# A change to a kernel

A Trainium2 kernel in raw Bass. Each change is traced through the code before it is run; then its result is given, and at the end why.

## The inputs

From the reference program:

~~~python
D_MODEL = 1024
BATCH = 1
SEQ = 256
DEPTH = 1
DEC_BATCH = 8
DEC_SEQ = 1
PAST_LEN = 256
PAGE_SIZE = 128
H_A = 4
DK_A = 128
DV_A = 128
W_A = H_A * DV_A
HGRN_CHUNK = 64
H_B = 4
DK_B = 64
DV_B = 2 * DK_B
QK_B = H_B * 2 * DK_B
W_B = H_B * DV_B
Q_BLOCK = 128
NEG_INF = -1e30
N_EXPERTS = 32
TOP_K = 4
D_FF = D_MODEL
SWIGLU_LIMIT = 7.0
SWIGLU_ALPHA = 1.702
MOE_BLOCK = 128
EPS = 1e-6
IN_SPLITS = (W_A, 2 * W_A, 3 * W_A, 4 * W_A, 4 * W_A + QK_B, 4 * W_A + 2 * QK_B,
             4 * W_A + 2 * QK_B + W_B, 4 * W_A + 2 * QK_B + W_B + D_MODEL)
D_IN = 4 * W_A + 2 * QK_B + W_B + 2 * D_MODEL
kernel_name = 'hgrn2_diffattn_moe_decoder_step'
~~~

The reference program's inputs, by name, type and shape:

~~~text
x_prompt: float32 [1, 256, 1024]
x_sample: float32 [8, 1, 1024]
cache_k: float32 [1, 20, 128, 4, 128]
cache_v: float32 [1, 20, 128, 4, 128]
state_hgrn: float32 [1, 8, 4, 128, 128]
page_table: int32 [8, 2]
c_prompt: float32 [1, 1024]
c_sample: float32 [8, 1024]
w_mod: float32 [1, 1024, 6144]
b_mod: float32 [1, 6144]
g_pre_mix: float32 [1, 1024]
g_post_mix: float32 [1, 1024]
g_pre_ffn: float32 [1, 1024]
g_post_ffn: float32 [1, 1024]
w_in: float32 [1, 1024, 5632]
hgrn_lb: float32 [2, 512]
g_hgrn: float32 [1, 4, 128]
lam_q1: float32 [1, 64]
lam_k1: float32 [1, 64]
lam_q2: float32 [1, 64]
lam_k2: float32 [1, 64]
g_subln: float32 [1, 128]
w_proj_a: float32 [1, 512, 1024]
w_proj_b: float32 [1, 512, 1024]
w_out: float32 [1, 1024, 1024]
w_router: float32 [1, 1024, 32]
b_router: float32 [1, 32]
w_gate_up: float32 [1, 32, 1024, 2048]
b_gate_up: float32 [1, 32, 2048]
w_down: float32 [1, 32, 1024, 1024]
b_down: float32 [1, 32, 1024]
~~~

## The kernel

This version passes the check below. Parts that the changes do not touch are left out, as marked.

~~~python
# ... lines 1 to 3 stand in the diff
import concourse.bass as bass
from concourse import mybir
F32 = mybir.dt.float32
BF16 = mybir.dt.bfloat16
I32 = mybir.dt.int32
U32 = mybir.dt.uint32
ALU = mybir.AluOpType
ACT = mybir.ActivationFunctionType
AX = mybir.AxisListType.X
P = 128
D = 1024
KC = D // P
TP = 256
NS = 8
T = TP + NS
NCH = 3
# ... lines 20 to 27 left out
E = 32
TOPK = 4
M = 32
MAXB = E + T * TOPK // M + 1
LIMIT = 7.0
ALPHA = 1.702
SIG_MAX = 1.0 / (1.0 + math.exp(-ALPHA * LIMIT))
EPS = 1e-6
LAM_INIT = 0.2
# ... lines 37 to 46 stand in the diff
                ("sbias", PAST + 1), ("pair", 32), ("selt", NS), ("maps", 2), ("lamc", 2), ("valid", 2)]
CONST = {}
_at = 0
for _n, _w in CONST_WIDTHS:
    CONST[_n] = (_at, _w)
    _at += _w
NCONST = _at
def constants():
    c = np.zeros((P, NCONST), np.float32)
    def put(name, a):
        at, w = CONST[name]
        c[: a.shape[0], at:at + w] = a
    p = np.arange(P)
    put("ident", np.eye(P))
    put("ones", np.ones((P, P)))
# ... lines 62 to 92 left out
UNITS = [("sc", i) for i in range(4)]
_mods = [("mod", g, k) for g in (1, 2) for k in range(KC)]
MODS_AFTER = 4 * [0] + 4 * [1] + 6 * [2] + 8 * [0]
for _i, _u in enumerate(IN_ORDER):
    for _half in range(2):
        UNITS.append(("in", _u, _half))
        _n = MODS_AFTER[2 * _i + _half]
# ... lines 100 to 103 left out
AUX_ORDER = ["vt"] + [f"xt{k}" for k in range(KC)] + """
# ... lines 105 to 108 left out
AUX_ORDER += "lp sm0 lc sm1 xs rt2 xa0 xa1 l0 rt0 xb0 xb1 l1 rt1".split()
CHUNKS = [2, 0, 1]
AUX = {n: i for i, n in enumerate(AUX_ORDER)}
PROJ_ORDER = [n for u in IN_ORDER for n in IN_NAMES[u]]
PROJ = {n: i for i, n in enumerate(PROJ_ORDER)}
NPROJ = len(PROJ_ORDER)
def build(nc, a, o):
    ctx = ExitStack()
    with ctx:
        def sb(name, shape, dt=F32):
            return ctx.enter_context(nc.sbuf_tensor(name, shape, dt))
        sems = {}
        def S(name):
# ... lines 122 to 128 stand in the diff
        at = 12 * SLOT
        for n, w in (("x", NCH * D), ("gates", 2 * KC * T), ("agT", H * T), ("va", 2 * W), ("vb", 2 * W), ("vas", W),
                     ("vbs", W), ("lamv", 256), ("cT", KC * 32), ("vrows", P), ("VTs", 72), ("VT", P)):
            low[n] = big[:, at:at + w]
            at += w
        assert at <= 9 * UNIT, at
        x = low["x"].rearrange("p (c d) -> p c d", c=NCH)
# ... lines 136 to 141 left out
        lamv = low["lamv"].rearrange("p (i n) -> p i n", i=4)
        cT = low["cT"].rearrange("p (k r) -> p k r", k=KC)
# ... lines 144 to 153 stand in the diff
        tok = sb("tok", [P, W])
        biases = sb("biases", [96, 2 * D], BF16)
        sel = sb("sel", [96, E], BF16)
        zeros = sb("zeros", [96, P], BF16)
        small = sb("small", [P, 672])
        A1 = sb("A1", [P, KC, 9])
        SH1 = sb("SH1", [P, KC, 9])
        A2 = sb("A2", [P, KC, 9])
        SH2 = sb("SH2", [P, KC, 9])
        tab = sb("tab", [1, E + 2], I32)
        used_tab = sb("used_tab", [1, E], I32)
        pgt = sb("pgt", [1, NS * NPG], I32)
# ... lines 166 to 169 left out
        def C(name, rows=P):
            at, w = CONST[name]
# ... lines 172 to 182 left out
        at = base + 4096 + H * T
        KT_ = late[:, at:at + H * T].rearrange("p (h t) -> p h t", h=H)
        ET_rows = late_tile(6, 2 * W).rearrange("p (c n) -> p c n", c=2)
        pa_tile = [late[:, base + 4096:base + 4096 + SLOT].rearrange("p (h n) -> p h n", h=H),
# ... lines 187 to 216 left out
        sh_pieces = late[:, 0:4 * SLOT].rearrange("p (i k n) -> p i k n", i=4, k=2)
# ... lines 218 to 222 left out
        wr = sb("wr", [P, KC, E])
# ... lines 224 to 238 left out
        at = 0
        for n, w in (("ssq", 3), ("rs", 3), ("lb", 12), ("omlb", 4), ("lam", 8), ("egl", 16), ("nm", 16),
                     ("l", 16), ("r", 16), ("snm", 1), ("sl", 1), ("sr", 1), ("top", 24), ("idx", 24),
                     ("idf", 24), ("ge", 12), ("gs", 3), ("gr", 3), ("g", 12), ("grel", 12),
                     ("nb", 32), ("incl", 32), ("cmp", 32), ("first", NCH), ("y2", 6), ("vaT", 32), ("vbT", 32),
                     ("osa", 32), ("osb", 32), ("gsl", 1), ("coef", 1), ("s2", 6), ("rs2", 3), ("lcon", 2 * E)):
            sm[n] = (at, w)
            at += w
        assert at <= 672, at
        def sv(n, lo=0, hi=None, rows=P, r0=0):
            s, w = sm[n]
            return small[r0:rows, s + lo:s + (w if hi is None else hi)]
        mo = {}
# ... lines 252 to 266 stand in the diff
        mask = cst[:, dead + 896:dead + 992].rearrange("p (c e) -> p c e", c=NCH)
        lg = cst[:, dead + 992:dead + 1088].rearrange("p (c e) -> p c e", c=NCH)
        picked = cst[:, dead + 1088:dead + 1472].rearrange("p (c k e) -> p c k e", c=NCH, k=TOPK)
        place = mo["Pm"].rearrange("p (c e) -> p c e", c=NCH)
        mo["eqG"] = cst[:, dead + 1088:dead + 1472]
        mo["Pg"] = cst[:, dead + 512:dead + 608]
        x1_last = modf[:, 0:D]
        squares = cst[:, dead:dead + 512]
        ffn_scale = [(0, 768, attf), (768, D, C("sbias")[:, 0:256])]
# ... lines 276 to 282 stand in the diff
            return tile[32 * j + 32 - NS:32 * j + 32, :].rearrange("t (u w) -> t u w", u=4)
        def own_cols_of(rows, j):
            return rows.rearrange("t (u g w) -> t g u w", u=4, g=4)[:, j]
        def x1_of(c):
            return x1_last if c == 1 else G[:, 1, :]
# ... lines 288 to 305 stand in the diff
            return PB[5 + (AUX[name] + 1) % 3]
        rows_of = [P, P, NS]
        def after_unit(n):
            u = UNITS[n]
            if u[0] == "mod":
# ... lines 311 to 313 left out
            if u[0] == "in" and u[1] == FIRST:
                return "aux_full", AUX["r4"] + 1
# ... lines 316 to 324 left out
        @block.sync
# ... lines 326 to 345 stand in the diff
                sp.dma_start(dst, src).then_inc(S("small_loaded"), 16)
            sp.dma_start(x[:, 0:2, :], a["x_prompt"][0].rearrange("(c p) d -> p c d", p=P)).then_inc(S("x_loaded"), 16)
            for n, u in enumerate(UNITS):
                if n >= 4:
                    sem, value = after_unit(n - 4)
                    sp.wait_ge(S(sem), value)
# ... lines 352 to 354 left out
                if u[0] == "mod":
                    src = wmod[:, u[2], u[1] * 2048:(u[1] + 1) * 2048]
                elif u[0] == "sc":
                    src = wmod[:, 2 * u[1]:2 * u[1] + 2, D:2 * D]
                    dst = dst.rearrange("p (k n) -> p k n", k=2)
                elif u[0] == "in":
                    src = win[:, :, u[1] * 512 + u[2] * 256:u[1] * 512 + (u[2] + 1) * 256]
                    dst = dst.rearrange("p (k n) -> p k n", k=KC)
                elif u[0] == "pb":
# ... lines 364 to 368 left out
                    dst = dst.rearrange("p (k n) -> p k n", k=2)
# ... lines 370 to 376 stand in the diff
                    load_unit(0)
                    sp.wait_ge(S("out_stored"), 32)
                    sp.wait_ge(S("oa_gated"), 1)
                    load_unit(8)
            sp.wait_ge(S("merge_full"), 2 * KC)
            sp.wait_ge(S("st_stored"), 16)
            for h in range(2):
                sp.wait_ge(S(f"s0_{h}_stored"), 32)
            for n in range(1, 4):
                load_unit(n)
            sp.wait_ge(S("merge_free"), 2 * KC)
            load_unit(7)
            load_unit(6)
            sp.wait_ge(S("wo_half_used"), 1)
            load_unit(4)
            sp.wait_ge(S("yo_full"), 5)
            load_unit(5)
            sp.wait_ge(S("x_spilled"), 16 * 5)
            sp.wait_ge(S("h2_ready"), 2)
# ... lines 396 to 416 stand in the diff
                cols = slice(j * 256, (j + 1) * 256)
                sp.dma_start(x1r[32 * j:32 * j + NS, 2, 0:256], x_spill[TP:T, cols]).then_inc(S("x1_back"), 16)
                sp.dma_start(g2r[32 * j:32 * j + NS, 1, 0:256], g_rows[1, 1:9, cols]).then_inc(S("g2_loaded"), 16)
            for j in range(2):
                sp.wait_ge(S("final_ready"), 3)
                sp.dma_start(o[1][:, 0, j * 256:(j + 1) * 256], outr[32 * j:32 * j + NS, 2, 0:256]
                             ).then_inc(S("samples_stored"), 16)
            sp.wait_ge(S("samples_stored"), 64)
        @block.gpsimd
        def _(pool):
            pool.dma_start(pgt[0:1, :], a["page_table"].rearrange("(a b) n -> a (b n)", a=1)).then_inc(S("pg_loaded"), 16)
            pool.dma_start(mod[0:4, 0, :].rearrange("j (s n) -> j s n", s=2),
# ... lines 429 to 435 stand in the diff
                pool.dma_start(mod[32 * j:32 * j + 9, 1:3, :], src).then_inc(S("bmod_loaded"), 16)
            for i, n in enumerate(("lam_q1", "lam_k1", "lam_q2", "lam_k2")):
                pool.dma_start(lamv[:, i, :], bass.AP(a[n].tensor, 0, [[0, P], [1, 64]])).then_inc(S("lam_loaded"), 16)
            pool.dma_start(bias_f[:, 0:2 * D], a["b_gate_up"][0]).then_inc(S("bias_loaded"), 16)
            for j in range(4):
                g = a["g_post_mix"] if j < 2 else a["g_post_ffn"]
                src = bass.AP(g.tensor, (j % 2) * 512, [[0, 32], [1, 512]])
                pool.dma_start(gpost[32 * j:32 * j + 32, :], src).then_inc(S("gpost_loaded"), 16)
            for j in range(2):
                src = bass.AP(a["g_pre_ffn"].tensor, j * 512, [[0, 32], [1, 512]])
                pool.dma_start(gpre[32 * j:32 * j + 32, :], src).then_inc(S("gpost_loaded"), 16)
            pool.dma_start(wr[:, :, :], a["w_router"][0].rearrange("(k p) e -> p k e", p=P)).then_inc(S("wr_loaded"), 16)
# ... lines 448 to 451 left out
            def pages(b, dst, cache, sem):
                for g in range(NPG):
                    page = pool.value_load(pgt[0:1, b * NPG + g:b * NPG + g + 1], min_val=0,
                                           max_val=a["cache_k"].shape[1] - 1)
# ... lines 456 to 488 left out
            for which, (g, first) in enumerate(((1, 0), (2, 2), (1, 2), (2, 0))):
                for i in range(2):
                    j = first + i
                    pool.dma_start(g_rows[which, :, i * 512:(i + 1) * 512],
                                   mod[32 * j:32 * j + 9, g, :]).then_inc(S("rows_stored"), 16)
# ... lines 494 to 499 left out
            pool.memset(wide[:, 2 * D:3 * D], 0.0).then_inc(S("zeroed"), 1)
# ... lines 501 to 517 left out
            for j in range(4):
                pool.dma_start(own_cols_of(x_spill[TP:T, :], j), own_rows(sx1, j)).then_inc(S("x_spilled"), 16)
            pool.wait_ge(S("x1_half"), 2)
            pool.dma_start(x_spill[0:P, :], x1_of(0)).then_inc(S("x_spilled"), 16)
            pool.wait_ge(S("x1_half"), 4)
            pool.dma_start(x_spill[P:TP, :], x1_last).then_inc(S("last_spilled"), 16)
# ... lines 524 to 531 stand in the diff
                                   ).then_inc(S("bdown_loaded"), 16)
        @block.tensor
        def _(pe):
            def begin(name):
                if AUX[name] >= 3:
                    pe.wait_ge(S("aux_free"), AUX[name] - 2)
                return aux(name)
            def full(mm):
                mm.then_inc(S("aux_full"), 1)
            def unit(*key):
                n = UNIT_AT[key]
                pe.wait_ge(S(f"piece{n % 4}_landed"), 16 * (n // 4 + 1))
# ... lines 544 to 553 left out
            def first_bias(bank, kind):
                pe.wait_ge(S("bmod_loaded"), 16)
                for j in range(4):
                    pe.matmul(bank[32 * j:32 * j + 32, 0:256], ident[0:4, j:j + 1].to_broadcast([4, 32]),
                              mod[0:4, 0, kind * 256:(kind + 1) * 256], start=True, stop=False,
# ... lines 559 to 562 left out
            def first_mods(bank, i, kind):
                if i == 0 and kind == 0:
                    first_bias(bank, kind)
# ... lines 566 to 572 stand in the diff
                        mm = pe.matmul(bank[32 * j:32 * j + 32, 0:256], cT[:, 2 * i + k, :], w[:, k, j * 256:(j + 1) * 256],
                                       start=False, stop=(i == 3 and k == 1))
# ... lines 575 to 581 left out
            def first_cols(name, kind):
                pe.wait_ge(S("mod_free" if kind == 0 else "sc_rows"), 1)
                bank = begin(name)
                for q in range(2):
                    mm = tr(bank[:, q * P:(q + 1) * P], mod[:, 0, kind * 256 + q * P:kind * 256 + (q + 1) * P])
# ... lines 587 to 739 left out
            def outer(pair, b):
                banks = [begin(f"ou{2 * pair + i}{b}") for i in range(2)]
                pe.wait_ge(S("aux_free"), AUX["kks"] + 1)
# ... lines 743 to 767 left out
            def out_b(h):
                bank = begin(f"ob{h}")
                pe.wait_ge(S("aux_free"), AUX[f"pt{h}"] + 1)
# ... lines 771 to 819 left out
            def logit_const_parts():
                bank = begin("lp")
                pe.wait_ge(S("wr_loaded"), 32)
                pe.wait_ge(S("aux_free"), AUX["mt1"] + 1)
# ... lines 824 to 868 left out
            def branch(name, src, first):
                for s in range(KC):
                    if first + s == 2:
                        head_sums("a", ETf)
# ... lines 873 to 879 stand in the diff
                        pe.wait_ge(S("merge_free"), i - 3)
# ... lines 881 to 888 left out
            branch("pa", OA, KC)
# ... lines 890 to 912 left out
            def samples_T():
                bank = begin("xs")
                pe.wait_ge(S("h2_ready"), 1)
# ... lines 916 to 918 left out
            def sample_logits():
# ... lines 920 to 922 left out
                for q in range(2):
                    for j in range(4):
                        at = (4 * q + j) * E
# ... lines 926 to 975 left out
            cols = [GU[:, c * E:(c + 1) * E] for c in range(NCH)]
# ... lines 977 to 982 left out
                pe.matmul(cols[c], C("ones", 32), mask[0:32, 2, :], start=True, stop=False, tile_position=(0, 0))
# ... lines 984 to 991 left out
            pe.matmul(sums, C("ones", 32), mask[0:32, 2, :], start=True, stop=False, tile_position=(0, 0))
# ... lines 993 to 995 left out
            pe.matmul(cols[1], C("tri"), mask[:, 1, :], start=False, stop=True).then_inc(S("counts_full"), 1)
            pe.matmul(sums, C("ones"), mask[:, 1, :], start=False, stop=True).then_inc(S("counts_full"), 1)
            def down_biases():
                pe.wait_ge(S("bdown_loaded"), 16 * 8)
                pe.wait_ge(S("gate_T_ready"), 1)
                for c in range(2):
                    for half in range(2):
                        for j in range(4):
                            rows = slice(32 * j, 32 * j + 32)
                            pe.matmul(acc(c, half)[rows, :], gate_T[rows, c * E:(c + 1) * E], b_down[half][rows, :],
                                      start=False, stop=False, tile_position=(32 * j, 32 * j))
                for j in range(4):
                    rows = slice(32 * j, 32 * j + 32)
# ... lines 1009 to 1011 left out
            def groups(row):
                return row.rearrange("p (t u h j c) -> p t j h u c", t=2, u=2, h=2, j=2)
            def gather():
# ... lines 1015 to 1019 left out
                for j in range(4):
                    rows = slice(32 * j, 32 * j + 32)
# ... lines 1022 to 1025 left out
            def scatter_prompt(last, chunks=(0, 1)):
                for c in chunks:
                    for half in range(2):
                        rows = slice(64 * half + 32 * c, 64 * half + 32 * c + 32)
# ... lines 1030 to 1032 left out
            def scatter_samples(last):
                for j in range(4):
                    rows = slice(32 * j, 32 * j + 32)
                    mm = pe.matmul(ACC2[32 * j:32 * j + NS, 0:256], mo["PgT"][rows, TP:T],
                                   mo["y"][rows, (j % 2) * 256:(j % 2 + 1) * 256], start=False, stop=last,
                                   tile_position=(32 * j, 32 * j))
                mm.then_inc(S("scattered"), 1)
            def gates_T():
                for c in range(2):
                    for j in range(4):
                        pe.matmul(GU[32 * j:32 * j + 32, c * P:(c + 1) * P], mo["Pg"][:, c * M:(c + 1) * M],
                                  ident, start=True, stop=True, tile_position=(0, 32 * j))
                for j in range(4):
                    mm = pe.matmul(GU[32 * j:32 * j + 32, TP:T], mo["Pg"][0:32, 2 * M:3 * M], C("selt", 32),
                                   start=True, stop=True, tile_position=(0, 32 * j))
                mm.then_inc(S("gates_turned"), 1)
            def gate_up(e, b):
                    pe.wait_ge(S("xT_ready"), b + 1)
                    pe.wait_ge(S("pgT_ready"), b + 1)
# ... lines 1052 to 1065 stand in the diff
                    pe.wait_ge(S("y_ready"), b + 1)
                    gather()
                    scatter_prompt(False)
                    scatter_samples(False)
                    pe.wait_ge(S("pg_ready"), b + 1)
                    pe.wait_ge(S("gu_free"), b + 1)
# ... lines 1072 to 1092 stand in the diff
            pe.wait_ge(S("h2_ready"), NCH)
            gather()
            pe.wait_ge(S("aux_free"), AUX["rt1"] + 1)
# ... lines 1096 to 1119 left out
            for j in range(4):
                rows = slice(64 * (j // 2), 64 * (j // 2) + 64)
# ... lines 1122 to 1125 left out
            for c in range(2):
                for half in range(2):
                    rows = slice(64 * half, 64 * half + 64)
# ... lines 1129 to 1136 left out
        def _(act):
# ... lines 1138 to 1162 left out
            for k in range(KC):
                act.wait_ge(S("aux_full"), AUX[f"xt{k}"] + 1)
                act.wait_ge(S("aux_free"), AUX[f"xt{k}"])
# ... lines 1166 to 1175 left out
            def prompt_exp(h, m):
                i = 2 * h + m
                act.wait_ge(S("s_ready"), i + 1)
                for q, (lo, hi) in enumerate(((0, P), (P, 3 * P))):
# ... lines 1180 to 1182 left out
            def take_rows(name, dst):
                for c in range(2):
                    do(act.activation(dst[:, c, :], bank(f"{name}{c}")[:, :], ACT.Copy), "proj_free")
                if name == "va":
                    act.wait_ge(S("aux_full"), AUX["vbT"] + 1)
                do(act.activation(tok[:, :], bank(f"{name}s")[:, :], ACT.Copy), "proj_free")
# ... lines 1189 to 1195 stand in the diff
            act.wait_ge(S("lam_dots"), 1)
            do(act.activation(sv("lam", 2, 4), sv("lam", 0, 2), ACT.Exp), "lam_exp")
# ... lines 1198 to 1235 left out
            act.wait_ge(S("aux_free"), AUX["ob3"] + 1)
# ... lines 1237 to 1249 left out
            act.wait_ge(S("aux_free"), AUX["na0"])
            for i in range(3):
                act.wait_ge(S("aux_full"), AUX[f"na{i}"] + 1)
# ... lines 1253 to 1260 left out
            def x1_square(c, i):
                act.wait_ge(S("x1_half"), 2 * c + i + 1)
                cols = slice(i * 512, (i + 1) * 512)
                do(act.activation(squares[:, :], x1_of(c)[:, cols], ACT.Square,
                                  accum_out=sv("s2", 2 * c + i, 2 * c + i + 1)), "squares_ready")
            def sum_root(name, c, at):
                act.wait_ge(S("squares_summed"), at)
                do(act.activation(sv(name, c, c + 1), sv(name, c, c + 1), ACT.Sqrt, scale=1.0 / D,
                                  bias=eps[:, :]), "roots_ready")
            def group_root(name, bank):
                act.wait_ge(S("aux_full"), AUX[bank] + 1)
                act.wait_ge(S("aux_free"), AUX[bank])
                do(act.activation(sv(name, 2, 3), aux(bank)[:, 0:1], ACT.Sqrt, scale=1.0 / D, bias=eps[:, :]), "samples_act")
                act.nop().then_inc(S("aux_free"), 1)
            def x1T_copy(c, i, name):
                act.wait_ge(S("aux_full"), AUX[name] + 1)
                act.wait_ge(S("aux_free"), AUX[name])
# ... lines 1278 to 1280 left out
            def parts_copy(c):
                act.wait_ge(S("aux_full"), AUX[f"l{c}"] + 1)
                act.wait_ge(S("aux_free"), AUX[f"l{c}"])
# ... lines 1284 to 1287 left out
            act.wait_ge(S("aux_full"), AUX["lp"] + 1)
            act.wait_ge(S("aux_free"), AUX["lp"])
# ... lines 1290 to 1297 left out
            act.wait_ge(S("aux_full"), AUX["xs"] + 1)
# ... lines 1299 to 1316 left out
            x1T_copy(1, 1, "xb1")
            parts_copy(1)
            act.wait_ge(S("P_ready"), 1)
            do(act.activation(places.rearrange("p c e -> p (c e)"), GU[:, 0:NCH * E], ACT.Copy), "samples_act")
            for step, c in enumerate(CHUNKS):
# ... lines 1322 to 1336 stand in the diff
            act.wait_ge(S("scattered"), nblocks + 1)
            do(act.activation(out_sq[:, 0:256], ACC2[:, 0:256], ACT.Square, accum_out=sv("y2", 4, 5)), "m2_ready")
            for c in range(2):
                act.wait_ge(S("scattered"), nblocks + 2 + c)
                for half in range(2):
                    if half:
                        act.wait_ge(S("gain_read"), 2 * c + 2)
                    do(act.activation(out_sq, acc(c, half), ACT.Square,
                                      accum_out=sv("y2", 2 * c + half, 2 * c + half + 1)), "m2_ready")
            def root(c):
                act.wait_ge(S("m2_summed"), c + 1)
                do(act.activation(sv("rs", c, c + 1), sv("ssq", c, c + 1), ACT.Sqrt, scale=1.0 / D,
# ... lines 1349 to 1367 left out
        def _(dve):
# ... lines 1369 to 1373 left out
            def bank(name):
                dve.wait_ge(S("aux_full"), AUX[name] + 1)
                return aux(name)
            def ts(out, in_, s1, s2, op0, op1=None, sem="dve_link"):
                do(dve.tensor_scalar(out, in_, s1, s2, op0, op1) if op1 is not None
                   else dve.tensor_scalar(out, in_, s1, None, op0), sem)
# ... lines 1380 to 1441 left out
            dve.wait_ge(S("aux_free"), AUX["mt0"])
            free()
            tt(hT[:, :, TP:T], hT[:, :, TP:T], A1[:, :, 1:9], ALU.mult)
            for k in range(KC):
                ts(hT[:, k, 0:TP], hT[:, k, 0:TP], A1[:, k, 0:1], None, ALU.mult, sem="hT_ready")
# ... lines 1447 to 1461 left out
            for k in range(KC):
                ts(hT[:, k, 0:TP], hT[:, k, 0:TP], SH1[:, k, 0:1], None, ALU.add, sem="hT_ready")
# ... lines 1464 to 1478 left out
            for i in range(2):
                cols = slice(i * D, (i + 1) * D)
# ... lines 1481 to 1497 left out
            def biased(h, m):
                i = 2 * h + m
                b = bank(f"sc{h}{m}")
                at, _w = CONST["bias"]
# ... lines 1502 to 1507 left out
            def difference(h):
# ... lines 1509 to 1512 left out
                for q, (lo, hi) in enumerate(((0, P), (P, 3 * P))):
                    r0, r1 = sv("r", 4 * h + q, 4 * h + q + 1), sv("r", 4 * h + 2 + q, 4 * h + 3 + q)
# ... lines 1515 to 1640 left out
            def head_sum(branch, msf):
                for i in range(3):
                    cols = slice(i * 352, (i + 1) * 352)
# ... lines 1644 to 1710 left out
            def y_gain(c, i):
                dve.wait_ge(S("squares_ready"), 4 * c + i + 1)
                dve.wait_ge(S("g1_loaded"), 48)
                cols = slice(i * 512, (i + 1) * 512)
# ... lines 1715 to 1719 left out
            def residual(c):
                dve.wait_ge(S("roots_ready"), 2 * c + 1)
                do(dve.reciprocal(sv("rs", c, c + 1), sv("rs", c, c + 1)))
                for i in range(2):
                    cols = slice(i * 512, (i + 1) * 512)
# ... lines 1725 to 1737 left out
            def h2_rows(c):
                for lo, hi, row in ffn_shift:
                    stt(xn[:, c, lo:hi], xn[:, c, lo:hi], sv("rs2", c, c + 1), row, ALU.mult, ALU.add)
                dve.nop().then_inc(S("h2_ready"), 1)
            def read_logits(c):
                stt(lg[:, c, :], bank(f"rt{c}")[:, 0:E], sv("rs2", c, c + 1), sv("lcon", 0, E), ALU.mult, ALU.add)
                dve.wait_ge(S("aux_free"), AUX[f"rt{c}"])
# ... lines 1745 to 1756 left out
            def top_less(c):
                ts(sv("gr", c, c + 1), sv("top", 8 * c, 8 * c + 1), -1.0, None, ALU.mult, sem="top_ready")
# ... lines 1759 to 1767 left out
            dve.wait_ge(S("aux_free"), AUX["lc"])
# ... lines 1769 to 1808 left out
            pos = GU[:, 0:NCH * E].rearrange("p (c e) -> p c e", c=NCH)
# ... lines 1810 to 1812 left out
            do(dve.scalar_tensor_tensor(P3, C("iota_slot").unsqueeze(1).to_broadcast([P, NCH, M]), 1.0,
                                        sv("first").unsqueeze(2).to_broadcast([P, NCH, M]), ALU.add, ALU.is_equal), "P_ready")
            over = mo["eq"][:, 0:9 * E].rearrange("p (e s) -> p e s", e=E)
            dve.wait_ge(S("counts_full"), 2)
            tt(over, DN[:, 0:E].unsqueeze(2).to_broadcast([P, E, 9]),
               C("steps").unsqueeze(1).to_broadcast([P, E, 9]), ALU.is_gt)
            do(dve.tensor_reduce(sv("nb"), over, AX, ALU.add))
            do(dve.tensor_tensor_scan(sv("incl"), C("ones")[:, 0:E], sv("nb"), 0.0, ALU.mult, ALU.add))
            do(dve.memset(tab[0:1, :], 0))
            dve.wait_ge(S("gathered"), 1)
# ... lines 1823 to 1829 stand in the diff
            do(dve.memset(mo["y"], 0.0), "y_ready")
            dve.nop().then_inc(S("gates_turned"), 1)
            tt(sv("cmp"), sv("incl"), sv("nb"), ALU.subtract)
            dve.wait_ge(S("samples_act"), 7)
            stt(place, sv("cmp").unsqueeze(1).to_broadcast([P, NCH, E]), float(M), places, ALU.mult, ALU.add)
            tt(picked, onehot, place.unsqueeze(2).to_broadcast([P, NCH, TOPK, E]), ALU.mult)
            do(dve.tensor_reduce(sv("grel"), picked.rearrange("p c k e -> p (c k) e"), AX, ALU.add))
            ts(sv("grel", 2 * TOPK, 3 * TOPK), sv("grel", 2 * TOPK, 3 * TOPK), C("valid")[:, 1:2], None, ALU.add)
            do(dve.tensor_tensor(eq3, iota, g3, ALU.is_equal))
            for step, c in enumerate(CHUNKS):
                dve.wait_ge(S("ge_ready"), step + 1)
                do(dve.reciprocal(sv("gs", c, c + 1), sv("gs", c, c + 1)))
                ts(sv("ge", 4 * c, 4 * c + 4), sv("ge", 4 * c, 4 * c + 4), sv("gs", c, c + 1), None, ALU.mult)
                pick = picked[:, c, :, :]
                tt(pick, onehot[:, c, :, :], sv("ge", 4 * c, 4 * c + 4).unsqueeze(2).to_broadcast([P, TOPK, E]), ALU.mult)
# ... lines 1845 to 1851 stand in the diff
                dve.tensor_tensor(eqG3, eq3, ge3, ALU.mult).then_inc(S("eqG_ready"), 1)
                dve.tensor_scalar(sv("grel"), sv("grel"), float(-M), None, ALU.add).then_inc(S("grel_moved"), 1)
# ... lines 1854 to 1857 left out
                dve.wait_ge(S("gathered"), b + 1)
# ... lines 1859 to 1880 stand in the diff
                expert_block(b)
                dve.wait_ge(S("y_copied"), b + 1)
                for j in range(4):
                    rows, other = slice(32 * j, 32 * j + 32), slice(32 * (j ^ 1), 32 * (j ^ 1) + 32)
                    mm = dve.tensor_tensor(mo["y"][rows, :], DN[rows, :], mo["y_part"][other, :], ALU.add)
# ... lines 1886 to 1889 left out
            def gained(c, half):
                cols = slice(half * 512, (half + 1) * 512)
                tt(outr[:, c, cols], acc(c, half), g2r[:, 0, cols], ALU.mult, "gain_read")
# ... lines 1893 to 1934 left out
~~~

## The check

Each version is built for the chip and then run in the instruction-level simulator with its race detector on. The run must end, and the outputs must be finite and agree with the reference within bounds. A version can fail by a data race, a semaphore race, a deadlock, NaN or inf, wrong values, a read of memory that it has not written, or a refusal by the build. The simulator fills memory that was never written with NaN and refuses most reads of bytes that still belong to an earlier tile.

## Change 1, to the kernel above

~~~diff
--- before.py
+++ after.py
@@ -1,3 +1,4 @@
+import collections
 import math
 from contextlib import ExitStack
 import numpy as np
@@ -37,10 +38,26 @@
 NEG = -1e30
 SLOT = 2048
 UNIT = 4096
-NSLOT = 10
+HALF = 2048
+NHALF = 21
+NFIRST = 10
 NU = 6
 NLOAD = E * NU
-LAST_ROWS = [(0, 2), (2, 3), (3, 4)]
+def half_place(m):
+    return (m + 1) % NHALF
+def in_halves(n):
+    return n >= NFIRST and (n % NU == 4 or half_place(2 * n + 1) == 0 or n == NLOAD - 1)
+HALF_LANDED = {}
+_count = collections.Counter({"part0_landed": 2, "part1_landed": 2, "part2_landed": 1, "w10_landed": 1})
+for _n in range(NLOAD):
+    _count[f"w{_n % (NFIRST + 1)}_landed"] += 1
+    HALF_LANDED[2 * _n] = (f"w{_n % (NFIRST + 1)}_landed", 16 * _count[f"w{_n % (NFIRST + 1)}_landed"])
+    HALF_LANDED[2 * _n + 1] = HALF_LANDED[2 * _n]
+    if in_halves(_n) and _n < NLOAD - 1:
+        _name = f"part{_count['halves'] % 3}_landed"
+        _count["halves"] += 1
+        _count[_name] += 1
+        HALF_LANDED[2 * _n + 1] = (_name, 16 * _count[_name])
 D_IN = 5632
 CONST_WIDTHS = [("ident", 128), ("onehot_e", E), ("ones", 128), ("tri", 128), ("iota_slot", M), ("iota_e", E),
                 ("steps", 9), ("slot", 1), ("causal", 128), ("bias", H * 384), ("scan", T),
@@ -122,7 +139,11 @@
             if name not in sems:
                 sems[name] = ctx.enter_context(nc.semaphore(name))
             return sems[name]
-        big = sb("big", [P, (NSLOT - 1) * UNIT])
+        halves = sb("halves", [P, NHALF * HALF + KC * T + 2 * D - UNIT])
+        mod = halves[:, 0:1536].rearrange("p (g n) -> p g n", g=3)
+        gpost = halves[:, 1536:HALF]
+        big = halves[:, HALF:HALF + (NFIRST - 1) * UNIT]
+        hTG = halves[:, (NHALF - 2) * HALF:]
         late = big[:, 0:8 * SLOT]
         ring = big[:, 8 * SLOT:12 * SLOT]
         low = {}
@@ -144,10 +165,7 @@
         vrows, VTs, VT = low["vrows"], low["VTs"], low["VT"]
         cst = sb("cst", [P, NCONST])
         wide = sb("wide", [P, NCH * D])
-        hTG = sb("hTG", [P, KC * T + 2 * D])
         hT = hTG[:, 0:KC * T].rearrange("p (k t) -> p k t", k=KC)
-        mod = sb("mod", [P, 3, 512])
-        gpost = sb("gpost", [P, 512])
         gpre = sb("gpre", [P, 512])
         G = hTG[:, KC * T:KC * T + 2 * D].rearrange("p (s n) -> p s n", s=2)
         att_even = sb("att", [P, 2, 384])
@@ -252,15 +270,17 @@
         modf = mod[:, :, :].rearrange("p g n -> p (g n)")
         attf = att_even[:, :, :].rearrange("p m n -> p (m n)")
         dead, _w = CONST["bias"]
-        mo["glu"], mo["lin"], mo["sig"] = (modf[0:64, i * 512:(i + 1) * 512] for i in range(3))
-        act_rows = modf[:, 2 * 512:2 * 512 + 256]
+        at, w = CONST["ones"]
+        mo["lin"] = cst[:, at:at + 256]
+        mo["sig"] = wide[:, 2 * D + 256:2 * D + 512]
         mo["y"] = tok[:, :]
         mo["y_part"] = cst[:, CONST["scan"][0] - 64:CONST["scan"][0] + 448]
         mo["eq"] = attf[:, 0:NCH * TOPK * M]
         mo["Pm"] = attf[:, 384:384 + NCH * M]
         mo["PgT"] = attf[:, 480:480 + T]
-        b_down = [modf[:, 0:512], gpost[:, :]]
-        gate_T = wr[:, :, :].rearrange("p k e -> p (k e)")[:, 0:NCH * E]
+        b_down = [gpre[:, :], wide[:, 2 * D + 512:3 * D]]
+        gate_T, places = (wr[:, :, :].rearrange("p k e -> p (k e)")[:, i * NCH * E:(i + 1) * NCH * E] for i in range(2))
+        places = places.rearrange("p (c e) -> p c e", c=NCH)
         mo["xT"] = cst[:, dead:dead + 256]
         mo["actT"] = cst[:, dead + 256:dead + 512]
         onehot = cst[:, dead + 512:dead + 896].rearrange("p (c k e) -> p c k e", c=NCH, k=TOPK)
@@ -276,7 +296,6 @@
         ffn_shift = [(0, 512, tok[:, :]), (512, D, gpost[:, :])]
         sh2, sx1, sgain, sscale = (wide[:, 2 * D + 256 * i:2 * D + 256 * (i + 1)] for i in range(4))
         lparts = wide[:, 2 * D + 512:2 * D + 768].rearrange("p (c t) -> p c t", c=2)
-        places = wide[:, 2 * D + 768:2 * D + 768 + NCH * E].rearrange("p (c e) -> p c e", c=NCH)
         sshift, h2sT = modf[:, 1024:1280], modf[:, 1280:1536]
         wr_s = gpre[:, 0:KC * E]
         def own_rows(tile, j):
@@ -288,18 +307,19 @@
         x1r = big[:, 3 * UNIT:3 * UNIT + NCH * D].rearrange("p (c d) -> p c d", c=NCH)
         g2r = big[:, 4 * UNIT:4 * UNIT + 2 * D].rearrange("p (s d) -> p s d", s=2)
         outr = big[:, 5 * UNIT:5 * UNIT + NCH * D].rearrange("p (c d) -> p c d", c=NCH)
-        out_sq = big[:, 2 * UNIT:2 * UNIT + 512]
+        out_sq = big[:, 6 * UNIT:6 * UNIT + 512]
         acc_of = {(0, 0): PB[0], (0, 1): PB[1], (1, 0): PB[2], (1, 1): PB[3]}
         GU = PB[4]
         DN, MISC, ACC2 = (PB[5 + ((AUX["rt1"] + 2) + i) % 3] for i in range(3))
         def acc(c, half):
             return acc_of[c, half][:, :]
-        def unit_slot(n):
-            if n % NSLOT == NSLOT - 1:
-                return hTG[:, 0:UNIT]
-            return big[:, (n % NSLOT) * UNIT:(n % NSLOT + 1) * UNIT]
-        def unit_landed(n):
-            return S(f"w{n % NSLOT}_landed"), 16 * (n // NSLOT + 1)
+        def half_tile(m):
+            return halves[:, half_place(m) * HALF:(half_place(m) + 1) * HALF]
+        def unit_tile(n):
+            return halves[:, half_place(2 * n) * HALF:half_place(2 * n) * HALF + UNIT]
+        def half_landed(m):
+            name, value = HALF_LANDED[m]
+            return S(name), value
         def slot(i):
             return ring[:, i * SLOT:(i + 1) * SLOT]
         def aux(name):
@@ -326,20 +346,23 @@
         def _(sp):
             wmod = a["w_mod"][0].rearrange("(k p) n -> p k n", p=P)
             win = a["w_in"][0].rearrange("(k p) n -> p k n", p=P)
-            def load_unit(n):
+            def unit_of(n):
                 e, u = n // NU, n % NU
                 if u < 4:
-                    src = a["w_gate_up"][0, e, u * 2 * P:(u + 1) * 2 * P, :].rearrange("(p r) n -> p (r n)", r=2)
-                else:
-                    src = a["w_down"][0, e, (u - 4) * 4 * P:(u - 3) * 4 * P, :].rearrange("(p r) n -> p (r n)", r=4)
-                sp.dma_start(unit_slot(n), src).then_inc(unit_landed(n)[0], 16)
+                    return a["w_gate_up"][0, e, u * 2 * P:(u + 1) * 2 * P, :].rearrange("(p r) n -> p (r n)", r=2)
+                return a["w_down"][0, e, (u - 4) * 4 * P:(u - 3) * 4 * P, :].rearrange("(p r) n -> p (r n)", r=4)
+            def load_unit(n):
+                sp.dma_start(unit_tile(n), unit_of(n)).then_inc(half_landed(2 * n)[0], 16)
+            def load_half(m):
+                cols = slice((m % 2) * HALF, (m % 2 + 1) * HALF)
+                sp.dma_start(half_tile(m), unit_of(m // 2)[:, cols]).then_inc(half_landed(m)[0], 16)
             def load_pa():
                 w = a["w_proj_a"][0].rearrange("(h p) n -> p h n", p=P)
                 sp.wait_ge(S("self_ready"), 1)
                 sp.wait_ge(S("pd_ready"), H)
-                sp.dma_start(pa_tile[0], w[:, :, 0:512]).then_inc(S("pa0_landed"), 16)
+                sp.dma_start(pa_tile[0], w[:, :, 0:512]).then_inc(S("part2_landed"), 16)
                 sp.wait_ge(S("ms_ready"), 1)
-                sp.dma_start(pa_tile[1], w[:, :, 512:1024]).then_inc(S("pa1_landed"), 16)
+                sp.dma_start(pa_tile[1], w[:, :, 512:1024]).then_inc(S("w10_landed"), 16)
             for dst, src in ((vrows[VC:VC + 8, :], a["c_prompt"].rearrange("a (k p) -> (a k) p", p=P)),
                              (vrows[VC + 8:VC + 72, :], a["c_sample"].rearrange("a (k p) -> (a k) p", p=P)),
                              (cst[:, 0:P + E], a["consts"][:, 0:P + E])):
@@ -370,7 +393,7 @@
                 sp.dma_start(dst, src).then_inc(S(f"piece{n % 4}_landed"), 16)
                 if u == ("in", FIRST, 1):
                     for i in range(4):
-                        sp.dma_start(sh_pieces[:, i, :, :], wmod[:, 2 * i:2 * i + 2, 0:D]).then_inc(S(f"sh{i // 2}_landed"), 16)
+                        sp.dma_start(sh_pieces[:, i, :, :], wmod[:, 2 * i:2 * i + 2, 0:D]).then_inc(S(f"part{i // 2}_landed"), 16)
                 if u == ("wo", 1):
                     sp.wait_ge(S("s0_ready"), H)
                     sp.wait_ge(S("oF_ready"), 1)
@@ -396,21 +419,30 @@
             sp.wait_ge(S("x1_half"), 4)
             sp.wait_ge(S("aux_full"), AUX["l1"] + 1)
             load_unit(9)
+            sp.wait_ge(S("last_spilled"), 16)
+            sp.wait_ge(S("h2_ready"), NCH)
+            load_half(2 * NFIRST)
             sp.wait_ge(S("tab_ready"), 1)
-            for n in range(NSLOT, NLOAD):
-                e, u = (n - NSLOT) // NU, (n - NSLOT) % NU
-                if n == NSLOT or u == 0:
-                    before = sp.value_load(used_tab[0:1, e:e + 1], min_val=0, max_val=NU * MAXB)
-                sp.wait_ge(S("w_used"), before + (u + 1))
-                if n < NLOAD - 1:
-                    load_unit(n)
-                else:
-                    src = a["w_down"][0, E - 1, 4 * P:8 * P, :].rearrange("(p r) n -> p (r n)", r=4)
-                    for i, (r0, r1) in enumerate(LAST_ROWS):
-                        cols = slice(r0 * D, r1 * D)
-                        sp.dma_start(unit_slot(n)[:, cols], src[:, cols]).then_inc(S(f"piece{i}_landed"), 16)
-            before = sp.value_load(used_tab[0:1, E - 2:E - 1], min_val=0, max_val=NU * MAXB)
-            sp.wait_ge(S("w_used"), before + NU)
+            user = -1
+            for n in range(NFIRST, NLOAD):
+                for m in range(2 * n, 2 * n + 2):
+                    if m < NHALF or (m % 2 == 0 and not in_halves(n)):
+                        continue
+                    e, h = (m - NHALF) // (2 * NU), (m - NHALF) % (2 * NU)
+                    if e != user:
+                        user = e
+                        before = sp.value_load(used_tab[0:1, e:e + 1], min_val=0, max_val=2 * NU * MAXB)
+                    sp.wait_ge(S("w_used"), before + (h + 1))
+                    if not in_halves(n):
+                        load_unit(n)
+                    elif m < 2 * NLOAD - 1:
+                        load_half(m)
+                    else:
+                        for i in range(2):
+                            sp.dma_start(half_tile(m)[:, i * D:(i + 1) * D], unit_of(n)[:, (2 + i) * D:(3 + i) * D]
+                                         ).then_inc(S(f"piece{i}_landed"), 16)
+            before = sp.value_load(used_tab[0:1, E - 2:E - 1], min_val=0, max_val=2 * NU * MAXB)
+            sp.wait_ge(S("w_used"), before + 2 * NU)
             sp.dma_start(x1r[:, 0:2, :], x_spill[0:TP, :].rearrange("(c p) d -> p c d", p=P)).then_inc(S("x1_back"), 16)
             sp.dma_start(g2r[:, 0, :], bass.AP(g_rows.tensor, 9 * D, [[0, P], [1, D]])).then_inc(S("g2_loaded"), 16)
             for j in range(4):
@@ -429,7 +461,7 @@
                            bass.AP(a["b_mod"].tensor, 0, [[256, 4], [D, 2], [1, 256]])).then_inc(S("bmod_loaded"), 16)
             pool.memset(mod[:, 1:3, :], 0.0).then_inc(S("zeroed"), 1)
             pool.wait_ge(S("hT_ready"), KC)
-            pool.wait_ge(S("sh1_landed"), 32)
+            pool.wait_ge(S("part1_landed"), 32)
             pool.wait_ge(S("zeroed"), 1)
             for j in range(4):
                 src = bass.AP(a["b_mod"].tensor, 2048 + j * 512, [[0, 9], [2048, 2], [1, 512]])
@@ -524,8 +556,7 @@
             pool.wait_ge(S("cst_loaded"), 16)
             pool.tensor_copy(sel[:, :], C("onehot_e", 96)).then_inc(S("sel_ready"), 1)
             pool.wait_ge(S("h2_ready"), NCH)
-            pool.wait_ge(S("aux_full"), AUX["xb1"] + 1)
-            pool.wait_ge(S("last_spilled"), 16)
+            pool.wait_ge(S("aux_full"), AUX["rt1"] + 1)
             for j in range(4):
                 for half in range(2):
                     pool.dma_start(b_down[half][32 * j:32 * j + 32, :], a["b_down"][0, :, half * 512:(half + 1) * 512]
@@ -566,7 +597,7 @@
                 if kind:
                     w = unit("sc", i).rearrange("p (k n) -> p k n", k=2)
                 else:
-                    pe.wait_ge(S(f"sh{i // 2}_landed"), 32)
+                    pe.wait_ge(S(f"part{i // 2}_landed"), 32)
                     w = sh_pieces[:, i, :, :]
                 for k in range(2):
                     for j in range(4):
@@ -873,7 +904,7 @@
                     if name == "pb":
                         w = unit(name, s // 4).rearrange("p (h n) -> p h n", h=H)
                     else:
-                        pe.wait_ge(S(f"pa{s // 4}_landed"), 16)
+                        pe.wait_ge(S("part2_landed" if s < 4 else "w10_landed"), 16)
                         w = pa_tile[s // 4]
                     i = first + s
                     if i >= 4:
@@ -1052,14 +1083,12 @@
                     for j in range(4):
                         pe.matmul(GU[32 * j:32 * j + 32, :], sel[:, e:e + 1].to_broadcast([96, M]), groups(biases[:, :])[:, j // 2, j % 2],
                                   start=True, stop=False)
-                    for u in range(4):
-                        pe.wait_ge(*unit_landed(e * NU + u))
-                        w = unit_slot(e * NU + u)
-                        for r in range(2):
-                            for j in range(4):
-                                mm = pe.matmul(GU[32 * j:32 * j + 32, :], mo["xT"][:, (2 * u + r) * M:(2 * u + r + 1) * M],
-                                               groups(w[:, r * 2 * D:(r + 1) * 2 * D])[:, j // 2, j % 2],
-                                               start=False, stop=(u == 3 and r == 1))
+                    for k in range(8):
+                        m = 2 * NU * e + k
+                        pe.wait_ge(*half_landed(m))
+                        for j in range(4):
+                            mm = pe.matmul(GU[32 * j:32 * j + 32, :], mo["xT"][:, k * M:(k + 1) * M],
+                                           groups(half_tile(m))[:, j // 2, j % 2], start=False, stop=(k == 7))
                         mm.then_inc(S("w_used"), 1)
             def rest(e, b):
                     pe.wait_ge(S("P_ready"), b + 2)
@@ -1072,21 +1101,19 @@
                     pe.wait_ge(S("sig_ready"), b + 1)
                     gates_T()
                     pe.wait_ge(S("actT_ready"), b + 1)
-                    for u in range(2):
-                        in_pieces = e * NU + 4 + u == NLOAD - 1
+                    for k in range(4):
+                        m = 2 * NU * e + 8 + k
+                        in_pieces = m == 2 * NLOAD - 1
                         if not in_pieces:
-                            pe.wait_ge(*unit_landed(e * NU + 4 + u))
-                        w = unit_slot(e * NU + 4 + u)
-                        for r in range(4):
+                            pe.wait_ge(*half_landed(m))
+                        for r in range(2):
                             if in_pieces:
-                                for i, (r0, _r1) in enumerate(LAST_ROWS):
-                                    if r == r0:
-                                        pe.wait_ge(S(f"piece{i}_landed"), 16 * (len(UNITS[i::4]) + 1))
+                                pe.wait_ge(S(f"piece{r}_landed"), 16 * (len(UNITS[r::4]) + 1))
                             for half in range(2):
-                                j = 2 * half + r % 2
-                                mm = pe.matmul(DN[32 * j:32 * j + 32, :], mo["actT"][:, (4 * u + r) * M:(4 * u + r + 1) * M],
-                                               w[:, r * D + half * 512:r * D + (half + 1) * 512],
-                                               start=(u == 0 and r < 2), stop=(u == 1 and r >= 2))
+                                j = 2 * half + r
+                                mm = pe.matmul(DN[32 * j:32 * j + 32, :], mo["actT"][:, (2 * k + r) * M:(2 * k + r + 1) * M],
+                                               half_tile(m)[:, r * D + half * 512:r * D + (half + 1) * 512],
+                                               start=(k == 0), stop=(k == 3))
                         mm.then_inc(S("w_used"), 1)
             add_zeros(2)
             pe.wait_ge(S("P_ready"), 1)
@@ -1189,7 +1216,7 @@
             for j in range(H):
                 take(QT, "bq", j, scale=0.125)
                 if j == 1:
-                    act.wait_ge(S("sh1_landed"), 32)
+                    act.wait_ge(S("part1_landed"), 32)
                     act.dma_start(cst[:, P + E:], a["consts"][:, P + E:]).then_inc(S("cst_loaded"), 16)
             for j in range(H):
                 take(KT_, "bk", j)
@@ -1322,15 +1349,18 @@
                 act.wait_ge(S("top_ready"), step + 1)
                 do(act.activation(sv("ge", 4 * c, 4 * c + 4), sv("top", 8 * c, 8 * c + 4), ACT.Exp,
                                   bias=sv("gr", c, c + 1), accum_out=sv("gs", c, c + 1)), "ge_ready")
-            act.wait_ge(S("last_spilled"), 16)
+            act.wait_ge(S("x_spilled"), 16 * 5)
             act.wait_ge(S("tab_ready"), 1)
             nblocks = act.value_load(tab[0:1, E:E + 1], min_val=1, max_val=MAXB)
             with act.Fori(0, nblocks) as b:
-                act.wait_ge(S("w_used"), b * NU + 4)
-                act.activation(mo["sig"], GU[0:64, :], ACT.Sigmoid, scale=ALPHA).then_inc(S("sig_ready"), 1)
+                act.wait_ge(S("w_used"), b * 2 * NU + 8)
+                for h in range(2):
+                    sig = act.activation(mo["sig"][64 * h:64 * h + 64, :], GU[0:64, h * 256:(h + 1) * 256], ACT.Sigmoid,
+                                         scale=ALPHA)
+                sig.then_inc(S("sig_ready"), 1)
                 act.wait_ge(S("gates_turned"), b + 2)
                 act.activation(mo["PgT"], GU[:, 0:T], ACT.Copy).then_inc(S("pgT_ready"), 1)
-                act.wait_ge(S("w_used"), b * NU + NU)
+                act.wait_ge(S("w_used"), b * 2 * NU + 2 * NU)
                 act.wait_ge(S("y_ready"), b + 1)
                 act.activation(mo["y_part"], DN[:, :], ACT.Copy).then_inc(S("y_copied"), 1)
             do(act.activation(sv("sl"), eps[:, :], ACT.Sqrt))
@@ -1823,7 +1853,7 @@
             dve.transpose(mo["xT"], MISC[:, 0:256]).then_inc(S("xT_ready"), 1)
             copy(tab[0:1, 1:E + 1], sv("incl", rows=1))
             ts(tab[0:1, E + 1:E + 2], sv("incl", E - 1, E, rows=1), -1.0, None, ALU.add)
-            ts(used_tab[0:1, :], sv("incl", rows=1), -1.0, float(NU), ALU.add, ALU.mult)
+            ts(used_tab[0:1, :], sv("incl", rows=1), -1.0, float(2 * NU), ALU.add, ALU.mult)
             dve.nop().then_inc(S("tab_ready"), 1)
             top_less(0)
             top_less(1)
@@ -1845,7 +1875,6 @@
                 do(dve.tensor_reduce(lg[:, c, :], pick.rearrange("p k e -> p e k"), AX, ALU.add))
             do(dve.transpose(gate_T, lg.rearrange("p c e -> p (c e)")))
             dve.nop().then_inc(S("gate_T_ready"), 1)
-            dve.wait_ge(S("last_spilled"), 16)
             nblocks = dve.value_load(tab[0:1, E:E + 1], min_val=1, max_val=MAXB)
             before_last = dve.value_load(tab[0:1, E + 1:E + 2], min_val=1, max_val=MAXB)
             def expert_block(b):
@@ -1859,22 +1888,24 @@
                 dve.tensor_reduce(P3, eq_sum, AX, ALU.add).then_inc(S("P_ready"), 1)
                 dve.wait_ge(S("gates_turned"), b + 1)
                 dve.tensor_reduce(Pg3, eqG_sum, AX, ALU.add).then_inc(S("pg_ready"), 1)
-                dve.wait_ge(S("w_used"), b * NU + 4)
-                dve.tensor_scalar(mo["lin"], GU[64:128, :], 1.0 + LIMIT, 1.0 - LIMIT, ALU.min, ALU.max
-                                  ).then_inc(S("lin_ready"), 1)
+                dve.wait_ge(S("w_used"), b * 2 * NU + 8)
+                for h in range(2):
+                    lin = dve.tensor_scalar(mo["lin"][64 * h:64 * h + 64, :], GU[64:128, h * 256:(h + 1) * 256],
+                                            1.0 + LIMIT, 1.0 - LIMIT, ALU.min, ALU.max)
+                lin.then_inc(S("lin_ready"), 1)
                 dve.wait_ge(S("lin_ready"), b + 1)
                 dve.wait_ge(S("sig_ready"), b + 1)
-                dve.scalar_tensor_tensor(mo["lin"], GU[0:64, :], LIMIT, mo["lin"], ALU.min, ALU.mult
-                                         ).then_inc(S("gu_free"), 1)
+                for h in range(2):
+                    rows = slice(64 * h, 64 * h + 64)
+                    lin = dve.scalar_tensor_tensor(mo["lin"][rows, :], GU[0:64, h * 256:(h + 1) * 256], LIMIT,
+                                                   mo["lin"][rows, :], ALU.min, ALU.mult)
+                lin.then_inc(S("gu_free"), 1)
                 dve.wait_ge(S("gu_free"), b + 1)
-                for h in range(2):
-                    cols = slice(h * 256, (h + 1) * 256)
-                    mm = dve.scalar_tensor_tensor(act_rows[64 * h:64 * h + 64, :], mo["sig"][:, cols], SIG_MAX,
-                                                  mo["lin"][:, cols], ALU.min, ALU.mult)
-                mm.then_inc(S("act_ready"), 1)
+                dve.scalar_tensor_tensor(mo["lin"], mo["sig"], SIG_MAX, mo["lin"], ALU.min, ALU.mult
+                                         ).then_inc(S("act_ready"), 1)
                 dve.wait_ge(S("act_ready"), b + 1)
                 dve.transpose(mo["actT"].rearrange("p (k m) -> p k m", m=M),
-                              act_rows.rearrange("p (u i r) -> p u r i", u=2, r=4)).then_inc(S("actT_ready"), 1)
+                              mo["lin"].rearrange("p (u i r) -> p u r i", u=2, r=4)).then_inc(S("actT_ready"), 1)
                 dve.wait_ge(S("gathered"), b + 2)
                 dve.transpose(mo["xT"], MISC[:, 0:256]).then_inc(S("xT_ready"), 1)
             with dve.Fori(0, before_last) as b:
~~~

### Trace

**Step 1. Inventory, in diff order.**
- Import of `collections`; `NSLOT`/`LAST_ROWS` go; `half_place`, `in_halves` and `HALF_LANDED` come in with semaphores `w0..w10` and `part0..part2`.
- `halves` replaces `big`, `hTG`, `mod` and `gpost` as views.
- `lin` moves to the `ones`/`tri` columns of `cst`, `sig` to `wide` 2D+256..512, `b_down` to `gpre` and `wide` 2D+512..3D, `places` to the upper part of `wr`; `act_rows` and `glu` go.
- `out_sq` moves to `6 * UNIT`; tile and landing helpers are rewritten.
- SP: `load_unit`, `load_half`, the early half 20, the new load loop, the final pieces and the closing wait. `sh*`/`pa*` semaphores become `part*`/`w10` on SP, Pool, PE and ACT.
- Pool: the `b_down` guard changes.
- PE: `gate_up` and `rest` go by halves, with 12 `w_used` per block.
- ACT: waits `x_spilled`, two sigmoid calls. DVE: `used_tab` scale, `last_spilled` wait dropped, new activation arithmetic.

**Step 2. Does the layout add up?** Total columns are 21·2048 + 2112 + 2048 − 4096 = 43072. Before: 36864 + 4160 + 1536 + 512 = 43072, so there is no growth. `hTG` starts at 19·2048 = 38912 and has 4160 columns, which is what `hT` and `G` need. `big` is 2048..38912, so the `low` and `late` views keep their relative places. Units 0..9 are at positions 1..20, the former slots. Position 0 is exactly `mod` (1536) and `gpost` (512).

**Step 3. Can a whole-unit load cross the wrap?** Unit n needs positions (2n+1)%21 and the next. The break is at 2n+2 ≡ 0 mod 21, giving n = 20, 41, ..., 188; `half_place(2 * n + 1) == 0` sends each to halves. Unit 10 starts at position 0 and is in halves because 10 % 6 = 4. No tile runs out.

**Step 4. Does each load wait for its slot's former user?** Half m replaces half m−21.
- First: n=10 skips m=20; m=21 gives e=0, h=0, waits for half 0 and writes position 1, half 0's place.
- n=11 is whole: m=22 is skipped, m=23 waits h=2, half 2. Its positions 2 and 3 held halves 1 and 2, used in order.
- Middle, n=20: m=40 to position 20 waits for half 19 (e=1, h=7); m=41 to position 0 waits for half 20.
- Last: m=383 waits for half 362, e=30, h=2; position 6.

`before` is `(incl-1)*12`, the blocks before the expert's last, so the wait meets the final use. `sv("incl")` scaled by `float(2 * NU)` agrees with 8 + 4 increments per block.

**Step 5. Can two DMAs in flight share a landing semaphore?** The Trainium skill warns in its DMA page that a count can be filled by a later DMA's early engine completions. For `w{n%11}`, unit n+11 waits at least for half 2n+1, after PE's wait for half 2n. For `part`, the order is 10, 16, 20, 22, 28, 34, 40, 41, 46: three entries apart is at least 12 units. A second half of n+12 waits for half 2n+4, past 2n+1. The rule holds.

Initial counts: `sh_pieces` give two to `part0` and two to `part1`; `pa_tile` gives one to `part2` and one to `w10`. PE, Pool and ACT wait 32, 16 and 16 as those need, before the merge that leads to `x1_half`, while half 20 (`w10` to 32) is issued after it. Half 21 takes `part0` to 48. Consistent.

**Step 6. Does half 20 destroy live `mod` or `gpost`?** `x1_last` is `modf[:, 0:D]`: its spill is held by `last_spilled`, its transposes `xb0`, `xb1` by the preceding `AUX["l1"] + 1`. `h2sT` feeds `rt2`, which precedes `l1` in `AUX_ORDER`. `ffn_shift` reads `gpost` in `h2_rows`, held by `h2_ready` at `NCH`. The loop no longer uses `modf`. These waits need nothing that SP loads later, so no cycle appears.

**Step 7. Are the moved buffers dead?**
- `lin` destroys `ones` and `tri`. Their printed last readers are the count matmuls, held by DVE's `counts_full` wait of 2, and the `incl` scan, earlier on DVE. The tail of PE is left out in part; a reader of `ones` there cannot be excluded.
- `sig` lies on `sx1`; ACT waits `x_spilled` 80 = four sample stores plus chunk 0. `sh2` lies below 2D+256 and is untouched.
- `b_down` covers `gpre` (`wr_s`, read for `rt2`) and `sgain`, `sscale`, `lparts`. `AUX["rt1"] + 1` with `h2_ready` comes after these uses; `places` has left the region.
- `places` is columns 96..192 of `wr`, `gate_T` 0..96. ACT writes after `P_ready` 1, after logits; DVE reads after `samples_act` 7.

**Step 8. Is the activation arithmetic legal and ordered?** `GU[64:128, h*256..]` goes to `lin[64h..]`, 64 partitions, starts at quadrants 0 or 64. `sig` reads rows 0..63 while `lin` reads rows 64..127: different bank quadrants, which the Trainium skill's PSUM page says do not collide. The next DVE read of rows 0..63 waits `sig_ready`. It has one SBUF and one PSUM input; the final product has two SBUF inputs, both starting at partition 0.

Only the second of each pair increments; ACT and DVE queues are strict FIFO. DVE waits `lin_ready`, `gu_free` and `act_ready` before each dependent read. Next block's `sig` needs `w_used` (b+1)·12+8, hence `xT_ready` b+2, posted after the product that reads the old `sig`. Rows 64h hold the same columns as the removed `act_rows`, so values agree.

**Step 9. Is PE's indexing the same?** k = 2u+r in `gate_up`: half k is `w[:, r*2D:]`. In `rest`, 2k+r equals the old 4u+r, and j = 2·half + r. `start=(k == 0)` opens each quadrant of `DN` once. ACT's waits 8 and 12 match. The last half comes in two pieces; r waits for `piece{r}`, cut at D.

**Step 10. Does the epilogue hit the last expert's weights?** Halves 372..383 sit at positions 16..20 and 0..6. `x1r` starts at 2048 + 12288 = 14336, position 7, into 8; `g2r` is position 9; `outr` 11 and 12; `out_sq` 26624, position 13. The old `out_sq` would have been position 5. SP waits for all of expert 30.

**Step 11. Weighing.** No printed line gives a fault. The riskiest new access is half 20 over `mod` and `gpost`, closed by `sp.wait_ge(S("h2_ready"), NCH)` with the `last_spilled` and `l1` waits. The remaining risk is an unprinted later reader of `ones` or `tri`. The forecast is a pass.

Verdict before the run: it passes the check (chance of passing: 82 in 100).

### Result

The version passed the check. It also gave the right result on a Trainium2 chip.

## Why change 1 passed

A near version failed with a semaphore race:

~~~text
SemaphoreRace: PE (I-3604) waits for semaphore $119 w0_landed >= 32, which can be met by SP (I-184) (incremented it to 32) and also by SP (I-251) (incremented it to 48): on hardware the wait may pass after either.
~~~

From that version to this one:

~~~diff
--- before.py
+++ after.py
@@ -49,8 +49,8 @@
     return n >= NFIRST and (n % NU == 4 or half_place(2 * n + 1) == 0 or n == NLOAD - 1)
 HALF_LANDED = {}
-_count = collections.Counter({"part0_landed": 2, "part1_landed": 2, "part2_landed": 1})
+_count = collections.Counter({"part0_landed": 2, "part1_landed": 2, "part2_landed": 1, "w10_landed": 1})
 for _n in range(NLOAD):
-    _count[f"w{_n % NFIRST}_landed"] += 1
-    HALF_LANDED[2 * _n] = (f"w{_n % NFIRST}_landed", 16 * _count[f"w{_n % NFIRST}_landed"])
+    _count[f"w{_n % (NFIRST + 1)}_landed"] += 1
+    HALF_LANDED[2 * _n] = (f"w{_n % (NFIRST + 1)}_landed", 16 * _count[f"w{_n % (NFIRST + 1)}_landed"])
     HALF_LANDED[2 * _n + 1] = HALF_LANDED[2 * _n]
     if in_halves(_n) and _n < NLOAD - 1:
@@ -363,5 +363,5 @@
                 sp.dma_start(pa_tile[0], w[:, :, 0:512]).then_inc(S("part2_landed"), 16)
                 sp.wait_ge(S("ms_ready"), 1)
-                sp.dma_start(pa_tile[1], w[:, :, 512:1024]).then_inc(S("pa1_landed"), 16)
+                sp.dma_start(pa_tile[1], w[:, :, 512:1024]).then_inc(S("w10_landed"), 16)
             for dst, src in ((vrows[VC:VC + 8, :], a["c_prompt"].rearrange("a (k p) -> (a k) p", p=P)),
                              (vrows[VC + 8:VC + 72, :], a["c_sample"].rearrange("a (k p) -> (a k) p", p=P)),
@@ -905,5 +905,5 @@
                         w = unit(name, s // 4).rearrange("p (h n) -> p h n", h=H)
                     else:
-                        pe.wait_ge(S("part2_landed" if s < 4 else "pa1_landed"), 16)
+                        pe.wait_ge(S("part2_landed" if s < 4 else "w10_landed"), 16)
                         w = pa_tile[s // 4]
                     i = first + s
~~~

The easiest place to break is the reuse of landing semaphores. The ring has 21 halves, so half m only waits for half m-21. In the loop, unit 20's first half (m=40) therefore waits for half 19 (e=1, h=7), one half before unit 10's half 20.

The near version counted with `_n % NFIRST`, so units 0, 10 and 20 all used `w0_landed`, with targets 16, 32 and 48. SP could issue half 40 as soon as half 19 was used, while PE had still to wait for half 20 at 32. The message fits: I-184 takes `w0_landed` to 32 (likely half 20) and I-251 to 48 (likely half 40), and PE's wait for 32 may pass after either. The Trainium skill's DMA page gives the rule: a later DMA's early engine completions can fill the count, so each slot in flight needs its own semaphore.

`f"w{_n % (NFIRST + 1)}_landed"` keeps it right. Unit n+11 starts at half 2n+22, which waits for half 2n+1, and PE waits for half 2n before that. Half 20 moves to `w10_landed`, counted from the `"w10_landed": 1` that the repair adds to the Counter for the load of `pa_tile[1]`, so its target is 32; it also no longer shares with unit 0, a pair the message does not name.

The trace in hindsight. The forecast was right. Step 5 decided it: unit n+11 waits for half 2n+1, after PE's wait for half 2n, and `part` entries three apart lie at least 12 units apart; both recount correctly.

Step 5 is false in "PE, Pool and ACT wait 32, 16 and 16": Pool and ACT wait for `part1_landed` at 32, and both waits at 16 are PE's, for `part2_landed` and `w10_landed`.

Step 7 rested partly on left-out lines: later readers of `ones` and `tri`, and the last readers of `wr` and `lparts`. The pass settles those doubts for the simulator, and the separate chip run gave the right result.

To carry over. When a load ring is cut into finer pieces, check for every pair of loads sharing a landing semaphore, unless the consumer waits only for their total, that the later is issued only after the consumer has passed its wait for the earlier, or after the earlier has landed in full; a modulus equal to the old slot count can be one too small.
